# A change to a kernel

A Trainium2 kernel in Tile for eight cores. Each change is traced through the code before it is run; then its result is given, and at the end why.

## The reference

~~~python
import jax, jax.numpy as jnp
from jax import lax
import numpy as np
D_MODEL = 2048
BATCH = 1
SEQ = 256
DEPTH = 1
GRID_W = 64
D_ATTN = D_MODEL // 2
HEAD_DIM = 128
N_ATTN_HEADS = D_ATTN // HEAD_DIM
WIN_R = 8
WIN_C = 16
D_REC = D_MODEL - D_ATTN
REC_BLOCKS = 8
REC_BLOCK_W = D_REC // REC_BLOCKS
CONV_W = 4
C_RG = 8.0
D_IN_PROJ = 3 * D_ATTN + 2 * D_REC
D_FF = -(-8 * D_MODEL // (3 * 256)) * 256
D_PLE = 256
EPS = 1e-6
NEG_INF = -1e9
kernel_name = "hymba_natten_rglru_sandwich_encoder"
def rms_norm(x, g):
    x32 = x.astype(jnp.float32)
    y = x32 * lax.rsqrt(jnp.mean(x32 * x32, axis=-1, keepdims=True) + EPS)
    return (y * g.astype(jnp.float32)).astype(x.dtype)
def neighborhood_attention(q, k, v, rpb):
    B, S, H, Dh = q.shape
    rows = S // GRID_W
    kr = min(WIN_R, rows)
    cols = jnp.arange(GRID_W)
    cstart = jnp.clip(cols - WIN_C // 2, 0, GRID_W - WIN_C)
    col_ok = (cols[None, :] >= cstart[:, None]) & (cols[None, :] < cstart[:, None] + WIN_C)
    dc_idx = jnp.clip(cols[None, :] - cols[:, None] + WIN_C - 1, 0, 2 * WIN_C - 2)
    bias_col = jnp.where(col_ok[None, None], rpb.astype(jnp.float32)[:, :, dc_idx], NEG_INF)
    scale = HEAD_DIM ** -0.5
    qg = (q * scale).reshape(B, rows, GRID_W, H, Dh)
    kg = k.reshape(B, rows, GRID_W, H, Dh)
    vg = v.reshape(B, rows, GRID_W, H, Dh)
    def row_block(r):
        rstart = jnp.clip(r - kr // 2, 0, rows - kr)
        q_r = lax.dynamic_index_in_dim(qg, r, axis=1, keepdims=False)
        k_r = lax.dynamic_slice_in_dim(kg, rstart, kr, axis=1)
        v_r = lax.dynamic_slice_in_dim(vg, rstart, kr, axis=1)
        dr_idx = rstart + jnp.arange(kr) - r + WIN_R - 1
        bias = jnp.take(bias_col, dr_idx, axis=1)
        s = jnp.einsum('bqhd,bkwhd->bhkqw', q_r, k_r,
                       preferred_element_type=jnp.float32) + bias
        pr = jax.nn.softmax(s, axis=(2, 4)).astype(v.dtype)
        return jnp.einsum('bhkqw,bkwhd->bqhd', pr, v_r)
    out = lax.map(row_block, jnp.arange(rows))
    return out.transpose(1, 0, 2, 3, 4).reshape(B, S, H * Dh)
def linear_scan(a, b):
    def combine(l, r):
        return (l[0] * r[0], r[0] * l[1] + r[1])
    return lax.associative_scan(combine, (a, b), axis=1)[1]
def rglru_bidirectional(xr, conv_w, conv_b, w_a, b_a, w_i, b_i, lam):
    B, S, _ = xr.shape
    left = CONV_W // 2
    xp = jnp.pad(xr, ((0, 0), (left, CONV_W - 1 - left), (0, 0)))
    xc = conv_b + xp[:, 0:S] * conv_w[0]
    for j in range(1, CONV_W):
        xc = xc + xp[:, j:j + S] * conv_w[j]
    xb = xc.reshape(B, S, REC_BLOCKS, REC_BLOCK_W)
    r_gate = jax.nn.sigmoid(
        jnp.einsum('bsnc,zncd->zbsnd', xb, w_a).reshape(2, B, S, D_REC) + b_a[:, None, None, :])
    i_gate = jax.nn.sigmoid(
        jnp.einsum('bsnc,zncd->zbsnd', xb, w_i).reshape(2, B, S, D_REC) + b_i[:, None, None, :])
    log_a = -C_RG * r_gate.astype(jnp.float32) * jax.nn.softplus(-lam.astype(jnp.float32))[:, None, None, :]
    a = jnp.exp(log_a)
    bterm = jnp.sqrt(-jnp.expm1(2.0 * log_a)) * i_gate.astype(jnp.float32) * xc.astype(jnp.float32)[None]
    h_fwd = linear_scan(a[0], bterm[0])
    h_bwd = jnp.flip(linear_scan(jnp.flip(a[1], axis=1), jnp.flip(bterm[1], axis=1)), axis=1)
    return (h_fwd + h_bwd).astype(xr.dtype)
def setup_float32(seed: int = 0) -> dict:
    key = jax.random.key(0)
    ks = jax.random.split(key, 32)
    f32 = jnp.float32
    def nrm(k, shape, scale):
        return jax.random.normal(k, shape, f32) * scale
    def gain(k, n):
        return 1.0 + 0.02 * jax.random.normal(k, (DEPTH, n), f32)
    u = jax.random.uniform(ks[10], (DEPTH, 2, D_REC), f32, minval=0.9, maxval=0.999)
    a0 = u ** (1.0 / C_RG)
    lam = jnp.log(a0) - jnp.log1p(-a0)
    return {
        "x": nrm(ks[0], (BATCH, SEQ, D_MODEL), 1.0),
        "p": nrm(ks[1], (DEPTH, BATCH, SEQ, D_PLE), 1.0),
        "g_mix_pre": gain(ks[2], D_MODEL),
        "w_in": nrm(ks[3], (DEPTH, D_MODEL, D_IN_PROJ), D_MODEL ** -0.5),
        "rpb": nrm(ks[4], (DEPTH, N_ATTN_HEADS, 2 * WIN_R - 1, 2 * WIN_C - 1), 0.02),
        "conv_w": nrm(ks[5], (DEPTH, CONV_W, D_REC), CONV_W ** -0.5),
        "conv_b": nrm(ks[6], (DEPTH, D_REC), 0.01),
        "w_rg_a": nrm(ks[7], (DEPTH, 2, REC_BLOCKS, REC_BLOCK_W, REC_BLOCK_W), REC_BLOCK_W ** -0.5),
        "b_rg_a": nrm(ks[8], (DEPTH, 2, D_REC), 0.01),
        "w_rg_i": nrm(ks[9], (DEPTH, 2, REC_BLOCKS, REC_BLOCK_W, REC_BLOCK_W), REC_BLOCK_W ** -0.5),
        "b_rg_i": nrm(ks[11], (DEPTH, 2, D_REC), 0.01),
        "lam": lam,
        "g_attn_out": gain(ks[12], D_ATTN),
        "g_rec_out": gain(ks[13], D_REC),
        "w_out": nrm(ks[14], (DEPTH, D_ATTN + D_REC, D_MODEL), (D_ATTN + D_REC) ** -0.5),
        "g_mix_post": gain(ks[15], D_MODEL),
        "g_ffn_pre": gain(ks[16], D_MODEL),
        "w_ffn_gate": nrm(ks[17], (DEPTH, D_MODEL, D_FF), D_MODEL ** -0.5),
        "w_ffn_up": nrm(ks[18], (DEPTH, D_MODEL, D_FF), D_MODEL ** -0.5),
        "w_ffn_down": nrm(ks[19], (DEPTH, D_FF, D_MODEL), D_FF ** -0.5),
        "g_ffn_post": gain(ks[20], D_MODEL),
        "g_ple_pre": gain(ks[21], D_MODEL),
        "w_ple_gate": nrm(ks[22], (DEPTH, D_MODEL, D_MODEL), D_MODEL ** -0.5),
        "w_ple_proj": nrm(ks[23], (DEPTH, D_PLE, D_MODEL), D_PLE ** -0.5),
        "g_ple_post": gain(ks[24], D_MODEL),
    }
def reference_float32(x, p, g_mix_pre, w_in, rpb, conv_w, conv_b, w_rg_a, b_rg_a, w_rg_i, b_rg_i,
              lam, g_attn_out, g_rec_out, w_out, g_mix_post, g_ffn_pre, w_ffn_gate,
              w_ffn_up, w_ffn_down, g_ffn_post, g_ple_pre, w_ple_gate, w_ple_proj, g_ple_post):
    B, S, _ = x.shape
    h = x
    for i in range(DEPTH):
        hn = rms_norm(h, g_mix_pre[i])
        u = hn @ w_in[i]
        q, k, v, xr, yg = jnp.split(
            u, [D_ATTN, 2 * D_ATTN, 3 * D_ATTN, 3 * D_ATTN + D_REC], axis=-1)
        attn = neighborhood_attention(
            q.reshape(B, S, N_ATTN_HEADS, HEAD_DIM),
            k.reshape(B, S, N_ATTN_HEADS, HEAD_DIM),
            v.reshape(B, S, N_ATTN_HEADS, HEAD_DIM), rpb[i])
        rec = rglru_bidirectional(xr, conv_w[i], conv_b[i], w_rg_a[i], b_rg_a[i],
                                  w_rg_i[i], b_rg_i[i], lam[i]) * jax.nn.gelu(yg)
        mixed = jnp.concatenate(
            [rms_norm(attn, g_attn_out[i]), rms_norm(rec, g_rec_out[i])], axis=-1) @ w_out[i]
        h = h + rms_norm(mixed, g_mix_post[i])
        fn = rms_norm(h, g_ffn_pre[i])
        ff = (jax.nn.silu(fn @ w_ffn_gate[i]) * (fn @ w_ffn_up[i])) @ w_ffn_down[i]
        h = h + rms_norm(ff, g_ffn_post[i])
        gate = jax.nn.sigmoid(rms_norm(h, g_ple_pre[i]) @ w_ple_gate[i])
        ple = p[i] @ w_ple_proj[i]
        h = h + rms_norm(gate * ple, g_ple_post[i])
    return h
_drawn_inputs = setup_float32
def setup_float32(seed=0):
    import zlib
    import numpy as np
    out = dict(_drawn_inputs(seed))
    spreads = {}
    factors = {'rpb': 5.932,
     'b_rg_a': 31.33,
     'b_rg_i': 8.0,
     'g_attn_out': 17.079,
     'g_rec_out': 16.081,
     'g_mix_post': 3.761,
     'g_ffn_pre': 3.951,
     'g_ffn_post': 19.011,
     'g_ple_pre': 32.015,
     'g_ple_post': 25.097}
    for name, (base, spread) in spreads.items():
        noise = np.random.default_rng([zlib.crc32(name.encode()), seed]).standard_normal(out[name].shape)
        drawn = base * np.exp(spread * noise) if base else spread * noise
        out[name] = __import__('jax').numpy.asarray(drawn.astype(out[name].dtype))
    for name, factor in factors.items():
        out[name] = (out[name] * factor).astype(out[name].dtype)
    return out
def setup_inputs():
    return {k: jnp.asarray(v).astype(jnp.bfloat16) for k, v in setup_float32(0).items()}
def reference(**inputs):
    out = reference_float32(**{k: v.astype(jnp.float32) for k, v in inputs.items()})
    return jax.tree.map(lambda v: v.astype(jnp.bfloat16), out)
~~~

## The kernel

This version passes the check below. Parts that the changes do not touch are left out, as marked.

~~~python
import concourse.bass as bass
from concourse import mybir
from concourse.masks import make_identity
F32 = mybir.dt.float32
BF16 = mybir.dt.bfloat16
U16 = mybir.dt.uint16
ACT = mybir.ActivationFunctionType
ALU = mybir.AluOpType
AX = mybir.AxisListType
ALL = ("core_a", "core_b", "hbm")
EPS = 1e-6
NEG = -1e9
P = 128
D = 2048
KD = 16
FF = 704
PAD_W = 64
def input_shard_spec():
    return {
        "rpb": (None, ALL, None, None),
        "conv_w": (None, None, ALL),
        "conv_b": (None, ALL),
# ... lines 23 to 39 left out
def kernel(tc, ins, outs):
# ... lines 41 to 43 left out
    with (
# ... lines 45 to 48 left out
        tc.tile_pool(name="dram", bufs=1, space=bass.MemoryType.DRAM) as dram,
        tc.manual_schedule(),
    ):
        def pt(shape, dt, name, tag=None):
            return pers.tile(shape, dt, name=name, tag=tag or name)
        def wt(shape, dt, name, bufs=None):
            kw = {} if bufs is None else {"bufs": bufs}
            return work.tile(shape, dt, name=name, tag=name, **kw)
        def mmt(name="mm"):
            return pmm.tile([P, 512], F32, name=name, tag="mm")
        def trt(name="tr"):
            return ptr.tile([P, 1024], BF16, name=name, tag="tr")
        def smt(name="sm"):
            return ptr.tile([P, 512], F32, name=name, tag="tr")
        def after(inst, first, sync=True):
            cls = mybir.DependencyClass.Sync if sync else mybir.DependencyClass.NoSync
            tc.add_manual_dep(inst.ins, first.ins.name, mybir.DependencyInfo(cls, mybir.DependencyReason.DATA),
                              reason="order by hand")
# ... lines 67 to 70 left out
        e2 = [pt([P, 8, W2], BF16, f"e2_{t}") for t in range(2)]
        e3 = [[pt([P, 8, 3, P], BF16, f"e3_{t}{c}") for c in range(2)] for t in range(2)]
        WH = 136
# ... lines 74 to 84 left out
        ones32 = pt([P, P], F32, "ones32")
# ... lines 86 to 92 left out
        ident32 = pt([P, P], F32, "ident32")
        nc.vector.tensor_copy(ident32[:], ident[:])
        def warm_pe(n):
            wps = mmt(name="wps")
            for _ in range(n):
                nc.tensor.matmul(wps[:], ident[:], warm[:], start=True, stop=True)
        warm_pe(3)
        issued = []
        def bulk(out_, in_, gate=None, depth=3):
            d = nc.sync.dma_start(out=out_, in_=in_)
            if len(issued) >= depth:
                after(d, issued[-depth])
            if gate is not None:
                after(d, gate)
            issued.append(d)
            return d
# ... lines 109 to 117 left out
        w_rg = pt([P, 2, 2, P], BF16, "w_rg")
        nc.gpsimd.dma_start(out=pad_sb[1:8, 0:31], in_=ins["rpb"][0, 0, 4:11, :])
        rows = pt([13, P], BF16, "rows")
        for r0, src, n in (
# ... lines 122 to 128 left out
        ):
            nc.gpsimd.dma_start(out=rows[r0:r0 + n, :], in_=src)
        pad_d = dram.tile([9, PAD_W], BF16, name="pad_d")
        nc.gpsimd.dma_start(out=pad_d[:], in_=pad_sb[:])
        nc.gpsimd.dma_start(out=w_rg[:, 0], in_=ins["w_rg_a"][0, :, 0].rearrange("z c d -> c z d"))
        nc.gpsimd.dma_start(out=w_rg[:, 1], in_=ins["w_rg_i"][0, :, 0].rearrange("z c d -> c z d"))
        grow_b = pt([16, 256], BF16, "grow_b")
        for j, name in enumerate(("g_ffn_pre", "g_ple_pre")):
            nc.gpsimd.dma_start(out=grow_b[8 * j:8 * j + 8, :], in_=ins[name][0].rearrange("(i c) -> i c", i=8))
        flip = pt([P, P], BF16, "flip")
        nc.gpsimd.memset(flip[:], 0.0)
        nc.gpsimd.affine_select(
            out=flip[:], in_=flip[:], pattern=[[1, P]], compare_op=ALU.not_equal, fill=1.0,
            base=-(P - 1), channel_multiplier=1,
        )
        mask = pt([P, 64], BF16, "mask")
        nc.gpsimd.memset(mask[:], 0.0)
        for rr in range(2):
            mq = mask[64 * rr:64 * rr + 64]
            nc.gpsimd.affine_select(
                out=mq[:, 0:48], in_=mq[:, 0:48], pattern=[[1, 48]],
                compare_op=ALU.is_ge, fill=NEG, base=8 - 63, channel_multiplier=1,
            )
            nc.gpsimd.affine_select(
                out=mq[:, 16:64], in_=mq[:, 16:64], pattern=[[-1, 48]],
                compare_op=ALU.is_gt, fill=NEG, base=63 + 8 - 16, channel_multiplier=-1,
            )
        w_in = pt([P, 5, KD, P], BF16, "w_in", "wbig")
        CH = {"xr": 3, "yg": 4, "q": 0, "k": 1, "v": 2}
        w_in_v = ins["w_in"][0].rearrange("(k p) c -> p k c", p=P)
# ... lines 159 to 168 left out
        gbc = pt([P, 5, 256], BF16, "gbc")
        bulk(gbc[:, 0], ins["g_mix_post"][0:1, :].to_broadcast([P, 256]), depth=8)
        bulk(gbc[:, 3], ins["g_ffn_pre"][0:1, bass.ds(pid * 256, 256)].to_broadcast([P, 256]), depth=8)
        ssx = pt([P, 2], F32, "ssx")
        ssq = pt([P, 2, 2], F32, "ssq")
        rx = pt([P, 2], F32, "rx")
        xT = pt([P, KD, 256], BF16, "xT")
        xfT = pt([P, KD, 256], BF16, "xfT")
        xgT = pt([P, KD, 256], BF16, "xgT", "xgo")
        bcx = pt([P, 256], F32, "bcx")
        vec = pt([P, 64], F32, "vec")
        def gcol(j, k):
            o = 16 + 24 * (k % 2) + 8 * j + k // 2
            return vec[:, o:o + 1]
        gvec = vec[:, 16:64].rearrange("p (b j) -> p b j", b=2)
        for g in range(2):
            for t in range(2):
                ps = trt("xps")
                for k in range(8):
                    kk = 8 * g + k
                    nc.tensor.transpose(ps[:, P * k:P * k + P], x_sb[t][:, P * kk:P * kk + P], ident[:])
                nc.vector.tensor_copy(
                    xT[:, 8 * g:8 * g + 8, P * t:P * t + P], ps[:].rearrange("p (k q) -> p k q", k=8))
# ... lines 192 to 196 left out
            if g == 0:
                gps = trt("gps")
                gv = grow_a[:].rearrange("j (b p) -> j b p", b=2)
                for b in range(2):
                    nc.tensor.transpose(gps[:, 8 * b:8 * b + 8], gv[:, b, :], ident[0:8, 0:8])
                nc.vector.tensor_copy(gvec[:, :, 0:8], gps[:, 0:16].rearrange("p (b j) -> p b j", b=2))
            for k in range(8 * g, 8 * g + 8):
                if k % 4 == 3:
                    nc.scalar.activation(xgT[:, k], xT[:, k], ACT.Copy, scale=gcol(0, k))
                else:
                    nc.vector.tensor_scalar_mul(xgT[:, k], xT[:, k], gcol(0, k))
        def rsqrt(dst, src):
            nc.gpsimd.tensor_tensor(dst, src, nhalf[:, 0:src.shape[1]], op=ALU.pow)
        nc.vector.scalar_tensor_tensor(ssx[:], ssq[:, 0], EPS, ssq[:, 1], op0=ALU.add, op1=ALU.add)
        rsqrt(rx[:], ssx[:])
        bias = pt([P, 384], BF16, "bias")
        base = pad_d[:]
        for rr in range(2):
            src = bass.AP(tensor=base.tensor, offset=base.offset + 16 + rr * PAD_W, ap=[[1, 64], [1, 384]])
            nc.gpsimd.dma_start(out=bias[64 * rr:64 * rr + 64, :], in_=src)
        vps = trt("vps")
        nc.tensor.transpose(vps[:, 0:13], rows[:, :], ident[0:13, 0:13])
        nc.vector.tensor_copy(vec[:, 0:13], vps[:, 0:13])
        cw = vec[:, 0:4]
# ... lines 221 to 226 left out
        def proj(ps, c, b, lo=0, hi=8):
            for i in range(lo, hi):
                k = 8 * b + i
                nc.tensor.matmul(ps[:, 0:256], w_in[:, c, k, :], xgT[:, k, :],
                                 start=(b == 0 and i == 0), stop=(b == 1 and i == 7))
        def bcast(dst_ps, r):
            dg = wt([P, P], F32, "diag")
            nc.vector.tensor_scalar_mul(dg[:], ident32[:], r)
            nc.tensor.matmul(dst_ps, ones32[:], dg[:], start=True, stop=True)
        ps_xr = mmt("ps_xr")
        proj(ps_xr, 3, 0)
        bps = smt("bps")
        for t in range(2):
            bcast(bps[:, P * t:P * t + P], rx[:, t:t + 1])
        nc.vector.tensor_copy(bcx[:], bps[:, 0:256])
        cdiag = pt([P, 4, P], BF16, "cdiag")
# ... lines 243 to 251 left out
        for j in range(4):
            nc.tensor.matmul(ps_xc[:, 0:256], cdiag[:, j], xrp[:, j:j + 256], start=(j == 0), stop=(j == 3))
        xc = pt([P, 256], BF16, "xc")
        nc.scalar.activation(xc[:], ps_xc[:, 0:256], ACT.Identity, bias=cb)
# ... lines 256 to 258 left out
        nc.vector.tensor_scalar_add(lnw[:, 1], lnw[:, 0], 1.0)
        nc.vector.tensor_scalar(lnw[:, 1], lnw[:, 1], -1.0, 1e-30, op0=ALU.add, op1=ALU.add)
        nc.vector.tensor_scalar_add(lnw[:, 2], lnw[:, 2], 1e-30)
        nc.vector.reciprocal(lnw[:, 1], lnw[:, 1])
        nc.vector.tensor_mul(lnw[:, 2], lnw[:, 2], lnw[:, 1])
        nc.vector.tensor_mul(lnw[:, 2], lnw[:, 2], lnw[:, 0])
        nc.vector.tensor_scalar(lnw[:, 3], vec[:, 9:11], -1.0, 0.0, op0=ALU.mult, op1=ALU.max)
        nc.vector.tensor_add(sp[:], lnw[:, 2], lnw[:, 3])
        sp4 = pt([P, 2], F32, "sp4")
# ... lines 268 to 272 left out
        for z in range(2):
            nc.tensor.matmul(ga[:, 256 * z:256 * z + 256], w_rg[:, 0, z], xc[:], start=True, stop=True)
        for z in range(2):
            nc.tensor.matmul(gi[:, 256 * z:256 * z + 256], w_rg[:, 1, z], xc[:], start=True, stop=True)
        proj(ps_q, 0, 1, 1, 8)
        qT = pt([P, 256], BF16, "qT")
        nc.vector.scalar_tensor_tensor(qT[:], ps_q[:, 0:256], P ** -0.5, bcx[:], op0=ALU.mult, op1=ALU.mult)
        tati = pt([P, 2, 2, 256], F32, "tati")
        ta, ti = tati[:, 0], tati[:, 1]
# ... lines 282 to 293 left out
        for t in range(2):
            nc.tensor.matmul(sc[t][:, 0:256].rearrange("p (r c) -> p r c", r=4), flip[:],
                             mask[:].rearrange("p (r c) -> p r c", r=1).to_broadcast([P, 4, 64]), start=True, stop=False)
            nc.tensor.matmul(sc[t][:, 0:256], flip[:], bias[:, 128 - 128 * t:384 - 128 * t], start=False, stop=False)
        proj(ps_k, 1, 1)
        a2 = pt([P, 2, 256], F32, "a2")
        for z in range(2):
            nc.vector.tensor_mul(a2[:, z], aa[:, z], aa[:, z])
            nc.vector.scalar_tensor_tensor(th[:, z], a2[:, z], 1.0, th[:, z], op0=ALU.add, op1=ALU.mult)
        kT = pt([P, 256], BF16, "kT")
        nc.vector.tensor_mul(kT[:], ps_k[:, 0:256], bcx[:])
        nc.vector.tensor_scalar_max(th[:], th[:], 1e-34)
        pv = [mmt(f"ps_v{t}") for t in range(2)]
        def vproj(b, t):
            for i in range(8):
                k = 8 * b + i
                nc.tensor.matmul(pv[t][:, 0:P], xgT[:, k, P * t:P * t + P], w_in[:, 2, k, :],
                                 start=(k == 0), stop=(k == KD - 1))
        vproj(0, 0)
        for t in range(2):
            nc.tensor.matmul(sc[t][:, 0:256], qT[:, P * t:P * t + P], kT[:], start=False, stop=True)
        vproj(0, 1)
        vproj(1, 0)
# ... lines 317 to 321 left out
        for t in range(2):
            s = sc[t][:, 0:256]
            nc.vector.tensor_reduce(mx[:, t, 0:1], s, axis=AX.X, op=ALU.max, negate=True)
            nc.scalar.activation(pb[t][:], s, ACT.Exp, bias=mx[:, t, 0:1], accum_out=mx[:, t, 1:2])
        for z in range(2):
            nc.vector.scalar_tensor_tensor(ti[:, z], ti[:, z], 1.0, xc[:], op0=ALU.add, op1=ALU.mult)
        rs = pt([P, 2], F32, "rs")
        nc.vector.reciprocal(rs[:], mx[:, :, 1])
# ... lines 330 to 336 left out
        for kt in range(2):
            for t in range(2):
                nc.tensor.transpose(ptp[:, 256 * kt + P * t:256 * kt + P * t + P], pb[t][:, P * kt:P * kt + P], ident[:])
        nc.vector.tensor_copy(pT[:].rearrange("p a b -> p (a b)"), ptp[:, 0:512])
        proj(ps_yg, 4, 0, 4, 8)
        ao = mmt("ps_ao")
        for kt in range(2):
            nc.tensor.matmul(ao[:, 0:256], vsb[:, kt], pT[:, kt], start=(kt == 0), stop=(kt == 1))
        nc.scalar.activation(th[:], th[:], ACT.Sqrt, scale=0.25)
        hf = pt([P, 2, 256], F32, "hf")
        nc.vector.tensor_mul(ti[:, 0], ti[:, 0], th[:, 0])
        nc.gpsimd.tensor_tensor(ti[:, 1], ti[:, 1], th[:, 1], op=ALU.mult)
        sq = pt([P, 2, 256], BF16, "sq")
        pay_a = pt([P, W1], BF16, "pay_a")
        pay_r = pt([P, W1], BF16, "pay_r")
        def tok_stats(pay, sqv, name):
            st = smt(name)
            for t in range(2):
                nc.tensor.matmul(st[:, t:t + 1], sqv[:, P * t:P * t + P], ones[:], start=True, stop=True)
            return nc.vector.tensor_scalar_add(pay[:, 256:260].bitcast(F32), st[:, 0:2], EPS / 8)
        nc.scalar.activation(sq[:, 0], ao[:, 0:256], ACT.Square)
        nc.scalar.activation(pay_a[:, 0:256], ao[:, 0:256], ACT.Copy, scale=vec[:, 11:12])
        proj(ps_yg, 4, 1, 0, 2)
        nc.vector.tensor_tensor_scan(hf[:, 0], aa[:, 0], ti[:, 0], 0.0, op0=ALU.mult, op1=ALU.add)
        tok_stats(pay_a, sq[:, 0], "st_a")
        proj(ps_yg, 4, 1, 2, 8)
        sent_a = nc.vector.tensor_tensor_scan(hf[:, 1, ::-1], aa[:, 1, ::-1], ti[:, 1, ::-1], 0.0, op0=ALU.mult, op1=ALU.add)
        yg = pt([P, 256], F32, "yg")
        nc.vector.tensor_mul(yg[:], ps_yg[:, 0:256], bcx[:])
# ... lines 366 to 374 left out
        NS = 2 + 2 + 2 + 4 + 3 + 2 + 3
        with tc.collective(
            replica_groups=[list(range(8))], shared_outs=[b[:] for b in shared], sems=NS
        ) as cc:
            nsem = [0]
            def bcast_all(dst, src):
                sem = cc.sems[nsem[0]]
                nsem[0] += 1
                inc = cc.remote_dma_broadcast_einops(
                    dst.bitcast(U16), src.bitcast(U16), remote_sem=sem, repeat="R p f -> S p R f")
                cc.wait_inc(sem, inc, acquire=[dst])
            bcast_all(e1a[:], pay_a[:])
            bcast_all(e1r[:], pay_r[:])
            gps = trt("gps2")
            gv = grow_b[:].rearrange("j (b p) -> j b p", b=2)
            for b in range(2):
                nc.tensor.transpose(gps[:, 16 * b:16 * b + 16], gv[:, b, :], ident[0:16, 0:16])
            nc.vector.tensor_copy(gvec[:, :, 8:24], gps[:, 0:32].rearrange("p (b j) -> p b j", b=2))
            ra = pt([P, 2], F32, "ra")
            rr_ = pt([P, 2], F32, "rr_")
            def branch_stats(e, r):
                st = wt([P, 2], F32, "st_e1")
                nc.vector.tensor_reduce(
                    st[:], e[:, :, 256:260].bitcast(F32).rearrange("p r s -> p s r"), axis=AX.X, op=ALU.add
                )
                rsqrt(r[:], st[:])
            xf_ops = []
            for k in range(KD):
                if k == 12:
                    branch_stats(e1a, ra)
                xf_ops.append(nc.vector.tensor_scalar_mul(xfT[:, k], xT[:, k], gcol(1, k)))
            branch_stats(e1r, rr_)
            def xple(ks):
                for k in ks:
                    nc.vector.tensor_scalar_mul(xT[:, k], xT[:, k], gcol(2, k))
            gate = xf_ops[4]
            wgu = [pt([P, KD, FF], BF16, f"wgu{j}") for j in range(2)]
            CHK = ((0, 384), (384, 704))
            WV = [ins[n][0].rearrange("(k p) c -> p k c", p=P) for n in ("w_ffn_gate", "w_ffn_up")]
            for c, (lo, hi) in enumerate(CHK):
                for g in range(4):
                    for w, v in zip(wgu, WV):
                        early = c == 0 and g == 0 and w is wgu[0]
                        bulk(w[:, 4 * g:4 * g + 4, lo:hi], v[:, 4 * g:4 * g + 4, lo:hi], sent_a if early else gate)
            for j, name in ((1, "g_ffn_post"), (2, "g_ple_post")):
                bulk(gbc[:, j], ins[name][0:1, :].to_broadcast([P, 256]))
            bulk(gbc[:, 4], ins["g_ple_pre"][0:1, bass.ds(pid * 256, 256)].to_broadcast([P, 256]))
            wdn = pt([P, 8, 6, 256], BF16, "wdn", "wbig")
            wd_v = ins["w_ffn_down"][0].rearrange("(r f) c -> f r c", r=8)
# ... lines 424 to 439 left out
            h2_loc = pt([P, 2, 256], BF16, "h2_loc", "rec")
            ssh = pt([P, 2], F32, "ssh")
            rh = pt([P, 2], F32, "rh")
            bcs = pt([P, 2, P], F32, "bcs", "aa")
            rmf = pt([P, 4], F32, "rmf")
            pay2 = [pt([P, W2], BF16, f"pay2_{t}") for t in range(2)]
            pay4 = [pt([P, W2], BF16, "pay4_0"), pt([P, 2, WH], BF16, "pay4_1")]
            rt = pt([P, 4, 2, P], F32, "rt", "tati")
            for pay_ in (*pay2, pay4[0]):
                nc.gpsimd.memset(pay_[:, 262:264].bitcast(F32), EPS / 8)
            nc.gpsimd.memset(pay4[1][:, :, 134:136].bitcast(F32), EPS / 16)
            ps_o = [[mmt(f"ps_o{a}{t}") for t in range(2)] for a in range(2)]
            for a, e in ((0, e1a), (1, e1r)):
                for t in range(2):
                    for i in range(8):
                        nc.tensor.matmul(ps_o[a][t][:, 0:256], e[:, i, P * t:P * t + P], w_out[:, a, i],
                                         start=(i == 0), stop=(i == 7))
            def send_elem(m, gp, gb, res, mgt, st):
                n = m.shape[1]
                mp = wt([P, 256], BF16, "mp")[:, 0:n]
                nc.vector.tensor_mul(mp, m, gp)
                nc.vector.tensor_mul(mgt, m, gb)
                j1 = wt([P, 256], BF16, "jb")
                nc.scalar.activation(j1[:, 0:n], m, ACT.Square, scale=D ** -0.5, accum_out=st[:, 0:1])
                j2 = wt([P, 256], F32, "jf", bufs=4)
                nc.vector.tensor_tensor_reduce(
                    out=j2[:, 0:n], in0=res, in1=mgt, scale=2.0 / D, scalar=0.0, op0=ALU.mult, op1=ALU.add,
                    accum_out=st[:, 1:2])
                return mp
            def send_tr(mp):
                tp = trt("tp")
                for b in range(mp.shape[1] // P):
                    nc.tensor.transpose(tp[:, P * b:P * b + P], mp[:, P * b:P * b + P], ident[:])
                return tp
            def send_end(tp, mgt, pay, st, dst):
                n = mgt.shape[1]
                j3 = wt([P, 256], BF16, "jb")
                nc.scalar.activation(j3[:, 0:n], mgt, ACT.Square, scale=D ** -0.5, accum_out=st[:, 2:3])
                nc.vector.tensor_copy(pay[:, 0:n], tp[:, 0:n])
                bcast_all(dst, pay)
            def sums_of(pay, n):
                return pay[:, n:n + 8].bitcast(F32)
            mts = []
            for t in range(2):
                mt = wt([P, 256], F32, "jf", bufs=4)
                nc.scalar.activation(mt[:], ps_o[0][t][:, 0:256], ACT.Copy, scale=ra[:, t:t + 1])
                mts.append(mt)
            def out_elem(t):
                m = wt([P, 256], F32, "m")
                nc.vector.scalar_tensor_tensor(m[:], ps_o[1][t][:, 0:256], rr_[:, t:t + 1], mts[t][:], op0=ALU.mult, op1=ALU.add)
                return send_elem(m[:], gpp[:, 0], gbc[:, 0], x_loc[:, t], mg[:, t], sums_of(pay2[t], 256))
            def gu(ps, lhs, w, lo, hi, ks, total=16, first=0):
                for n_, k in enumerate(ks):
                    nc.tensor.matmul(ps[:, 0:hi - lo], lhs(k), w[:, k, lo:hi],
                                     start=(first + n_ == 0), stop=(first + n_ == total - 1))
            KS = list(range(KD))
            def gu2(pair, lhs, c, ks, first=0):
                lo, hi = CHK[c]
                for n_, k in enumerate(ks):
                    for w, po in zip(wgu, pair):
                        nc.tensor.matmul(po[:, 0:hi - lo], lhs(k), w[:, k, lo:hi],
                                         start=(first + n_ == 0), stop=(first + n_ == KD - 1))
            xf = [lambda k, t=t: xfT[:, k, P * t:P * t + P] for t in range(2)]
            ef = [lambda k, t=t: e2[t][:, k // 2, P * (k % 2):P * (k % 2) + P] for t in range(2)]
            mp0 = out_elem(0)
            tp0 = send_tr(mp0)
            send_end(tp0, mg[:, 0], pay2[0][:], sums_of(pay2[0], 256), e2[0][:])
            mp1 = out_elem(1)
            p1 = (mmt("p1g"), mmt("p1u"))
            gu2(p1, xf[0], 0, KS[:4])
            tp1 = send_tr(mp1)
            send_end(tp1, mg[:, 1], pay2[1][:], sums_of(pay2[1], 256), e2[1][:])
            gu2(p1, xf[0], 0, KS[4:12], 4)
            acc = pt([P, 1280], F32, "acc", "xgo")
            sums = [acc[:, 384 * j:384 * j + 384] for j in range(2)]
            c1 = [acc[:, 768 + 256 * t:1024 + 256 * t] for t in range(2)]
            xple(range(KD))
            wpg = pt([P, KD, 256], BF16, "wpg", "wog")
            wpg_v = ins["w_ple_gate"][0].rearrange("(k p) c -> p k c", p=P)
            for q in range(2):
                bulk(wpg[:, 8 * q:8 * q + 8], wpg_v[:, 8 * q:8 * q + 8])
            def sums_view(e):
                n = 256 if len(e.shape) == 3 else P
                v = e[:].rearrange("p r (h c) -> p r h c", h=1) if len(e.shape) == 3 else e[:]
                return v[:, :, :, n:n + 8].bitcast(F32).rearrange("p r h s -> p s r h")
            def recv_stats(ev, ss_old, ss_new, r_new, rm):
                st = wt([P, 4], F32, "st_e2")
                nc.vector.tensor_reduce(st[:, 0:1], ev[:, 0:4:3], axis=AX.XYZ, op=ALU.add)
                rsqrt(rm, st[:, 0:1])
                nc.vector.tensor_reduce(st[:, 1:3], ev[:, 1:3], axis=AX.XY, op=ALU.add)
                u = wt([P, 1], F32, "u")
                nc.vector.scalar_tensor_tensor(u[:], st[:, 2:3], rm, st[:, 1:2], op0=ALU.mult, op1=ALU.add)
                nc.vector.scalar_tensor_tensor(ss_new, u[:], rm, ss_old, op0=ALU.mult, op1=ALU.add)
                g = wt([P, 1], F32, "guard")
                nc.vector.tensor_scalar_max(g[:], ss_new, EPS)
                rsqrt(r_new, g[:])
            late0 = pt([P, 2, 2, 3, P], BF16, "late0", "xo0")
            late1 = pt([P, 2, FF], BF16, "late1", "xo1")
            act = [late1[:, t] for t in range(2)]
            pay3 = [[late0[:, t, c] for c in range(2)] for t in range(2)]
            for t in range(2):
                nc.gpsimd.memset(pay3[t][1][64:128, 2, :], 0.0)
            recv_stats(sums_view(e2[0]), ssx[:, 0:1], ssh[:, 0:1], rh[:, 0:1], rmf[:, 0:1])
            recv_stats(sums_view(e2[1]), ssx[:, 1:2], ssh[:, 1:2], rh[:, 1:2], rmf[:, 1:2])
            p2 = (mmt("p2g"), mmt("p2u"))
            gu2(p2, ef[0], 0, KS[:8])
            gu2(p2, ef[0], 0, KS[8:12], 8)
            gu2(p1, xf[0], 0, KS[12:], 12)
            for a_, b_ in zip(sums, p1):
                nc.scalar.copy(a_, b_[:, 0:384])
            bc = smt("ps_bc")
            for t in (1, 0):
                bcast(bc[:, P * t:P * t + P], rmf[:, t:t + 1])
            nc.scalar.copy(bcs[:, 1], bc[:, P:2 * P])
            nc.scalar.copy(bcs[:, 0], bc[:, 0:P])
            gu2(p2, ef[0], 0, KS[12:], 12)
            def form(t, cs):
                for c in cs:
                    tmp = rt[:, c % 4]
                    nc.vector.tensor_mul(tmp, e2[t][:, c, 0:256].rearrange("p (b q) -> p b q", b=2),
                                         bcs[:, t:t + 1].to_broadcast([P, 2, P]))
                    dst = xfT[:, 2 * c:2 * c + 2, P * t:P * t + P]
                    nc.vector.tensor_add(dst, dst, tmp)
            def gate_up(t, c, g, u):
                n = CHK[c][1] - CHK[c][0]
                lo, hi = CHK[c]
                sg = wt([P, 384], F32, "sg")
                nc.scalar.activation(sg[:, 0:n], g, ACT.Silu, scale=rh[:, t:t + 1])
                nc.vector.scalar_tensor_tensor(act[t][:, lo:hi], u, rh[:, t:t + 1], sg[:, 0:n], op0=ALU.mult, op1=ALU.mult)
            def act_tr(t, c):
                tp = trt("tp3")
                if c == 0:
                    av = act[t][:, 0:384].rearrange("q (p j) -> q j p", j=3)
                    for j in range(3):
                        nc.tensor.transpose(tp[:, P * j:P * j + P], av[:, j, :], ident[:])
                    nc.vector.tensor_copy(pay3[t][0].rearrange("p a b -> p (a b)"), tp[:, 0:384])
                else:
                    av = act[t][:, 384:640].rearrange("q (p j) -> q j p", j=2)
                    for j in range(2):
                        nc.tensor.transpose(tp[:, P * j:P * j + P], av[:, j, :], ident[:])
                    nc.tensor.transpose(tp[0:64, 256:384], act[t][:, 640:704], ident[:])
                    nc.vector.tensor_copy(pay3[t][1][:, 0:2].rearrange("p a b -> p (a b)"), tp[:, 0:256])
                    nc.vector.tensor_copy(pay3[t][1][0:64, 2], tp[0:64, 256:384])
                bcast_all(e3[t][c][:].rearrange("p r j q -> p r (j q)"), pay3[t][c].rearrange("p j q -> p (j q)"))
            form(1, range(8))
            q10 = (mmt("ps_g"), mmt("ps_u"))
            gu2(q10, xf[1], 0, range(12))
            for a_, b_ in zip(sums, p2):
                nc.vector.scalar_tensor_tensor(a_, b_[:, 0:384], rmf[:, 0:1], a_, op0=ALU.mult, op1=ALU.add)
            gate_up(0, 0, sums[0], sums[1])
            form(0, range(2))
            act_tr(0, 0)
            form(0, range(2, 8))
            gu2(q10, xf[1], 0, range(12, KD), 12)
            q01 = (mmt("ps_g"), mmt("ps_u"))
            gu2(q01, xf[0], 1, range(KD))
            gate_up(1, 0, q10[0][:, 0:384], q10[1][:, 0:384])
            nc.vector.tensor_mul(gpp[:, 1], gbc[:, 1], gbc[:, 4])
            pay2b = [pt([P, 256], BF16, f"pay2b{t}", tg) for t, tg in enumerate(("pay_a", "pay_r"))]
            dl = []
            for t in range(2):
                d = pt([P, 256], BF16, f"dl{t}", ("qT", "kT")[t])
                nc.vector.scalar_tensor_tensor(d[:], mg[:, t], rmf[:, t:t + 1], gbc[:, 4], op0=ALU.mult, op1=ALU.mult)
                dl.append(d)
                nc.vector.scalar_tensor_tensor(h_loc[:, t], mg[:, t], rmf[:, t:t + 1], x_loc[:, t], op0=ALU.mult, op1=ALU.add)
            act_tr(1, 0)
            q11 = (mmt("ps_g"), mmt("ps_u"))
            gu2(q11, xf[1], 1, range(8))
            gate_up(0, 1, q01[0][:, 0:320], q01[1][:, 0:320])
            act_tr(0, 1)
            gu2(q11, xf[1], 1, range(8, KD), 8)
            gate_up(1, 1, q11[0][:, 0:320], q11[1][:, 0:320])
            ssh2 = pt([P, 2], F32, "ssh2")
            rh2 = pt([P, 2], F32, "rh2")
            SEQ = [(0, r, j, P) for r in range(8) for j in range(3)]
            SEQ += [(1, r, j, P) for r in range(8) for j in range(2)] + [(1, r, 2, 64) for r in range(8)]
            def down(ps, t, lo, hi, cols=slice(0, 256)):
                for n_ in range(lo, hi):
                    c, r, j, kk = SEQ[n_]
                    nc.tensor.matmul(ps[:, 0:cols.stop - cols.start], e3[t][c][0:kk, r, j], wdn[0:kk, r, 3 * c + j, cols],
                                     start=(n_ == 0), stop=(n_ == 47))
            def resid(t):
                dst = xT[:, :, P * t:P * t + P].rearrange("p (r b) q -> p r b q", b=2)
                nc.vector.tensor_add(dst, dst, e2b[t][:, :, 0:256].rearrange("p r (b q) -> p r b q", b=2))
            ps_d = mmt("ps_d0")
            ps_dh = [mmt(f"ps_d1{h}") for h in range(2)]
            down(ps_d, 0, 0, 16)
            act_tr(1, 1)
            for t in range(2):
                tp = send_tr(dl[t])
                nc.scalar.copy(pay2b[t][:], tp[:, 0:256])
                bcast_all(e2b[t][:, :, 0:256], pay2b[t][:])
            pTt = pt([P, 2, 256], BF16, "pTt", "pT")
            pps = trt("pps")
            for t in range(2):
                pv_ = p_sb[:, t].rearrange("q (p b) -> q b p", b=2)
                for b in range(2):
                    nc.tensor.transpose(pps[:, 256 * b + P * t:256 * b + P * t + P], pv_[:, b, :], ident[:])
            nc.vector.tensor_copy(pTt[:].rearrange("p a b -> p (a b)"), pps[:, 0:512])
            down(ps_d, 0, 16, 40)
            ple = [pt([P, 256], F32, f"ple{t}", tg) for t, tg in enumerate(("yg", "y2"))]
            pl = mmt("ps_ple")
            for t in range(2):
                for b in range(2):
                    nc.tensor.matmul(pl[:, 256 * t:256 * t + 256], pTt[:, b, P * t:P * t + P], wpp[:, b],
                                     start=(b == 0), stop=(b == 1))
            for t in range(2):
                nc.scalar.mul(ple[t][:], pl[:, 256 * t:256 * t + 256], 0.5)
            down(ps_d, 0, 40, 48)
            H = [slice(P * h, P * h + P) for h in range(2)]
# ... lines 650 to 655 left out
            def elem1(h):
                return send_elem(ps_dh[h][:, 0:P], gpp[:, 1, H[h]], gbc[:, 1, H[h]], h_loc[:, 1, H[h]], fg[:, 1, H[h]],
                                 sums_of(pay4[1][:, h], P))
            def end1(tp, h):
                send_end(tp, fg[:, 1, H[h]], pay4[1][:, h], sums_of(pay4[1][:, h], P), e4[1][:, :, h])
# ... lines 661 to 667 left out
            pay6 = [pt([P, 1, 260], BF16, "pay6_0"), pt([P, 2, 132], BF16, "pay6_1")]
            nc.gpsimd.memset(pay6[0][:, :, 258:260].bitcast(F32), EPS / 8)
            nc.gpsimd.memset(pay6[1][:, :, 130:132].bitcast(F32), EPS / 16)
            e6v = [e6[0][:].rearrange("p r (h c) -> p r h c", h=1)[:, :, :, 0:260],
                   e6[1][:].rearrange("p r (h c) -> p r h c", h=2)]
            def ple_mm(ps, lhs, ks, cols=slice(0, 256), first=0):
                for n_, k in enumerate(ks):
                    nc.tensor.matmul(ps[:, 0:cols.stop - cols.start], lhs(k), wpg[:, k, cols],
                                     start=(first + n_ == 0), stop=(first + n_ == KD - 1))
            xp = [lambda k, t=t: xT[:, k, P * t:P * t + P] for t in range(2)]
            ep = [lambda k: e4[0][:, k // 2, P * (k % 2):P * (k % 2) + P], lambda k: e4[1][:, k // 2, k % 2, 0:P]]
            def ple_a(t):
                recv_stats(sums_view(e4[t]), ssh[:, t:t + 1], ssh2[:, t:t + 1], rh2[:, t:t + 1], rmf[:, 2 + t:3 + t])
                rmh = wt([P, 1], F32, "rmh")
                nc.vector.tensor_scalar_mul(rmh[:], rmf[:, 2 + t:3 + t], 0.5)
                nc.vector.scalar_tensor_tensor(h2_loc[:, t], fg[:, t], rmf[:, 2 + t:3 + t], h_loc[:, t], op0=ALU.mult, op1=ALU.add)
                bcast_all(e5[t], h2_loc[:, t])
                return rmh
            def ple_b(t, ps, rmh, h, cols):
                n = cols.stop - cols.start
                s = wt([P, 256], F32, "jf", bufs=4)[:, 0:n]
                nc.vector.scalar_tensor_tensor(s, ps[:, 0:n], rmh[:], c1[t][:, cols], op0=ALU.mult, op1=ALU.add)
                tg = wt([P, 256], F32, "jf", bufs=4)[:, 0:n]
                nc.scalar.activation(tg, s, ACT.Tanh, scale=rh2[:, t:t + 1])
                return tg
            def ple_c(t, tg, h, cols):
                n = cols.stop - cols.start
                z = wt([P, 256], F32, "m")[:, 0:n]
                nc.vector.scalar_tensor_tensor(z, tg, 1.0, ple[t][:, cols], op0=ALU.add, op1=ALU.mult)
                j4 = wt([P, 256], BF16, "jb")
                nc.scalar.activation(j4[:, 0:n], z, ACT.Square, scale=D ** -0.5,
                                     accum_out=pay6[t][:, h, n:n + 2].bitcast(F32))
                nc.vector.tensor_mul(pay6[t][:, h, 0:n], z, gbc[:, 2, cols])
                bcast_all(e6v[t][:, :, h], pay6[t][:, h])
            F = slice(0, 256)
# ... lines 703 to 705 left out
            end1(tp2, 1)
            ple_mm(pp[0], xp[0], range(4, KD), F, 4)
            nc.scalar.mul(c1[0], pp[0][:, 0:256], 0.5)
            rmh0 = ple_a(0)
            pq0 = mmt("ps_q0")
            ple_mm(pq0, ep[0], range(KD))
            ple_mm(pp[1], xp[1], range(KD))
            tg0 = ple_b(0, pq0, rmh0, 0, F)
            nc.scalar.mul(c1[1], pp[1][:, 0:256], 0.5)
            ple_c(0, tg0, 0, F)
            pq1 = [mmt(f"ps_q1{h}") for h in range(2)]
            for h in range(2):
                ple_mm(pq1[h], ep[1], range(0, KD, 2), H[h])
            rmh1 = ple_a(1)
            for h in range(2):
                ple_mm(pq1[h], ep[1], range(1, KD, 2), H[h], 8)
            tgs = [ple_b(1, pq1[h], rmh1, h, H[h]) for h in range(2)]
            for h in range(2):
                ple_c(1, tgs[h], h, H[h])
            o_all = pt([P, 2, 8, 256], BF16, "o_all", "xgo")
            for t in range(2):
                n = 256 // e6v[t].shape[2]
                st = wt([P, 1], F32, "st_e6")
                nc.vector.tensor_reduce(st[:], e6v[t][:, :, :, n:n + 4].bitcast(F32), axis=AX.XYZ, op=ALU.add)
                rz = wt([P, 1], F32, "rz")
                rsqrt(rz[:], st[:])
                o = o_all[:, t].rearrange("p r (h c) -> p r h c", c=n)
# ... lines 733 to 742 left out
~~~

## The check

Each version is built for the chip and then run in the instruction-level simulator with its race detector on. The run must end, and the outputs must be finite and agree with the reference within bounds. A version can fail by a data race, a semaphore race, a deadlock, NaN or inf, wrong values, a read of memory that it has not written, or a refusal by the build. The simulator fills memory that was never written with NaN and refuses most reads of bytes that still belong to an earlier tile. Tile gives a tile its slot at its first write; tiles of one tag take their slots in the order in which the code first writes them, while other ready work may be reordered; a deadlock over slots is found when the kernel is built.

## Change 1, to the kernel above

~~~diff
--- before.py
+++ after.py
@@ -522,11 +522,13 @@
                 n = 256 if len(e.shape) == 3 else P
                 v = e[:].rearrange("p r (h c) -> p r h c", h=1) if len(e.shape) == 3 else e[:]
                 return v[:, :, :, n:n + 8].bitcast(F32).rearrange("p r h s -> p s r h")
-            def recv_stats(ev, ss_old, ss_new, r_new, rm):
+            def recv_stats(ev, ss_old, ss_new, r_new, rm, early=None):
                 st = wt([P, 4], F32, "st_e2")
                 nc.vector.tensor_reduce(st[:, 0:1], ev[:, 0:4:3], axis=AX.XYZ, op=ALU.add)
                 rsqrt(rm, st[:, 0:1])
                 nc.vector.tensor_reduce(st[:, 1:3], ev[:, 1:3], axis=AX.XY, op=ALU.add)
+                if early is not None:
+                    early()
                 u = wt([P, 1], F32, "u")
                 nc.vector.scalar_tensor_tensor(u[:], st[:, 2:3], rm, st[:, 1:2], op0=ALU.mult, op1=ALU.add)
                 nc.vector.scalar_tensor_tensor(ss_new, u[:], rm, ss_old, op0=ALU.mult, op1=ALU.add)
@@ -539,27 +541,34 @@
             pay3 = [[late0[:, t, c] for c in range(2)] for t in range(2)]
             for t in range(2):
                 nc.gpsimd.memset(pay3[t][1][64:128, 2, :], 0.0)
-            recv_stats(sums_view(e2[0]), ssx[:, 0:1], ssh[:, 0:1], rh[:, 0:1], rmf[:, 0:1])
-            recv_stats(sums_view(e2[1]), ssx[:, 1:2], ssh[:, 1:2], rh[:, 1:2], rmf[:, 1:2])
+            bc = [smt("ps_bc") for t in range(2)]
+            dgs = {}
+            def bcast_rm(t):
+                def make():
+                    dgs[t] = wt([P, P], F32, "diag")
+                    nc.vector.tensor_scalar_mul(dgs[t][:], ident32[:], rmf[:, t:t + 1])
+                return make
+            def bcast_end(t):
+                nc.tensor.matmul(bc[t][:, 0:P], ones32[:], dgs[t][:], start=True, stop=True)
+                nc.scalar.copy(bcs[:, t], bc[t][:, 0:P])
+            for t in range(2):
+                recv_stats(sums_view(e2[t]), ssx[:, t:t + 1], ssh[:, t:t + 1], rh[:, t:t + 1], rmf[:, t:t + 1], bcast_rm(t))
             p2 = (mmt("p2g"), mmt("p2u"))
-            gu2(p2, ef[0], 0, KS[:8])
-            gu2(p2, ef[0], 0, KS[8:12], 8)
+            gu2(p2, ef[0], 0, KS[:9])
+            bcast_end(1)
+            bcast_end(0)
+            gu2(p2, ef[0], 0, KS[9:12], 9)
             gu2(p1, xf[0], 0, KS[12:], 12)
             for a_, b_ in zip(sums, p1):
                 nc.scalar.copy(a_, b_[:, 0:384])
-            bc = smt("ps_bc")
-            for t in (1, 0):
-                bcast(bc[:, P * t:P * t + P], rmf[:, t:t + 1])
-            nc.scalar.copy(bcs[:, 1], bc[:, P:2 * P])
-            nc.scalar.copy(bcs[:, 0], bc[:, 0:P])
             gu2(p2, ef[0], 0, KS[12:], 12)
-            def form(t, cs):
+            def form(t, cs, eng=nc.vector, o=0):
                 for c in cs:
-                    tmp = rt[:, c % 4]
-                    nc.vector.tensor_mul(tmp, e2[t][:, c, 0:256].rearrange("p (b q) -> p b q", b=2),
-                                         bcs[:, t:t + 1].to_broadcast([P, 2, P]))
+                    tmp = rt[:, o + c % 2]
+                    eng.tensor_tensor(tmp, e2[t][:, c, 0:256].rearrange("p (b q) -> p b q", b=2),
+                                      bcs[:, t:t + 1].to_broadcast([P, 2, P]), op=ALU.mult)
                     dst = xfT[:, 2 * c:2 * c + 2, P * t:P * t + P]
-                    nc.vector.tensor_add(dst, dst, tmp)
+                    eng.tensor_tensor(dst, dst, tmp, op=ALU.add)
             def gate_up(t, c, g, u):
                 n = CHK[c][1] - CHK[c][0]
                 lo, hi = CHK[c]
@@ -581,16 +590,19 @@
                     nc.vector.tensor_copy(pay3[t][1][:, 0:2].rearrange("p a b -> p (a b)"), tp[:, 0:256])
                     nc.vector.tensor_copy(pay3[t][1][0:64, 2], tp[0:64, 256:384])
                 bcast_all(e3[t][c][:].rearrange("p r j q -> p r (j q)"), pay3[t][c].rearrange("p j q -> p (j q)"))
-            form(1, range(8))
+            form(1, range(5))
+            form(0, (6, 7), nc.gpsimd, 2)
             q10 = (mmt("ps_g"), mmt("ps_u"))
-            gu2(q10, xf[1], 0, range(12))
+            gu2(q10, xf[1], 0, range(14))
             for a_, b_ in zip(sums, p2):
                 nc.vector.scalar_tensor_tensor(a_, b_[:, 0:384], rmf[:, 0:1], a_, op0=ALU.mult, op1=ALU.add)
+            form(1, range(5, 7))
             gate_up(0, 0, sums[0], sums[1])
-            form(0, range(2))
+            form(1, range(7, 8))
+            form(0, range(1))
             act_tr(0, 0)
-            form(0, range(2, 8))
-            gu2(q10, xf[1], 0, range(12, KD), 12)
+            form(0, range(1, 6))
+            gu2(q10, xf[1], 0, range(14, KD), 14)
             q01 = (mmt("ps_g"), mmt("ps_u"))
             gu2(q01, xf[0], 1, range(KD))
             gate_up(1, 0, q10[0][:, 0:384], q10[1][:, 0:384])
~~~

### Trace

**Step 1. Hunks in order.**
- Hunk 1: `recv_stats` gains `early`, called after the two reductions and before `u`. It touches no buffer by itself.
- Hunk 2a: the single `bc = smt("ps_bc")` becomes two tiles of tag `tr`. Two `diag` tiles (work pool, `[P, P]` F32) are written from `early`; `bcast_end` holds the matmul and the ScalarE copy into `bcs[:, t]`.
- Hunk 2b: the p2 matmuls are cut at `KS[:9]`, `KS[9:12]`, `KS[12:]`, with the broadcasts moved between the first two.
- Hunk 2c: `form` gains `eng` and `o`; the scratch index goes from `c % 4` to `o + c % 2`; the operations become `tensor_tensor`.
- Hunk 3: `form(1, range(8))` is split into `range(5)`, `range(5, 7)`, `range(7, 8)`. `form(0, (6, 7))` moves to GpSimd. The first q10 part grows from `range(12)` to `range(14)`. `form(0, ...)` is split as 0 and 1 to 5.

**Step 2. `early` and the diagonals.** Is `rmf[:, t]` written before `tensor_scalar_mul(dgs[t][:], ident32[:], rmf[:, t:t + 1])`? `rsqrt(rm, st[:, 0:1])` writes `rm = rmf[:, t:t + 1]` on GpSimd, and `early()` stands two calls later. The read is traced after the write, so Tile adds the wait. All operands are SBUF F32. The remaining reads of `st` and `rm` are unchanged. This access is sound.

**Step 3. Slots of `diag`.** Both diagonals are written, t=0 then t=1, before either is read; `bcast_end(1)` reads `dgs[1]` first and `bcast_end(0)` reads `dgs[0]` second. With one slot, the write of `dgs[1]` would need `dgs[0]` released by a PE matmul queued behind one that needs `dgs[1]`: a cycle. With two slots there is none. The work pool's default `bufs` is in the left-out lines, so its count cannot be read. The call `wt([P, 256], F32, "jf", bufs=4)` shows that four is an exception, but fixes no default. No fault can be asserted here.

**Step 4. Slots of `tr`.** `bc[0]` and `bc[1]` are made together, but a slot is given at the first write. The writes come as `bc[1]`, ScalarE copy, `bc[0]`, ScalarE copy. Each tile's last reader precedes the next one's first write, so even one slot would serve. The next `tr` tile is `tp3` in `act_tr(0, 0)`, later still. ScalarE may read `bc[1]` while PE writes `bc[0]` only if they hold separate slots; two live PSUM tiles never share a bank. No conflict follows.

**Step 5. The p2 chain.** The pieces are k = 0..8 (first=0), 9..11 (first=9) and 12..15 (first=12). `start` is true only at index 0 and `stop` only at 12+3=15. The broadcast matmuls between them write another bank, so their `start=True` clears nothing of p2: the Trainium skill limits the cleared zero region to the bank that holds the output. The chain is whole.

**Step 6. `form` on GpSimd.** The inputs are `e2[0][:, c, 0:256]`, `bcs[:, 0:1]` broadcast to `[P, 2, P]`, `rt` and `xfT`, all in SBUF; the ban on PSUM for GpSimd is not touched. GpSimd with `o=2` and c = 6, 7 uses `rt[:, 2]` and `rt[:, 3]`. VectorE uses `rt[:, 0]` and `rt[:, 1]`. The sets are disjoint, and re-use within one engine is tracked. `bcs[:, 0]` is written by `bcast_end(0)` earlier in the code.

Does it disturb p1, which needs the raw `xfT` for t=0 at k = 12..15? `gu2(p1, xf[0], 0, KS[12:], 12)` comes before `form(0, (6, 7), nc.gpsimd, 2)`, so the add waits for those reads. For q01, formed chunks are c = 6, 7 (GpSimd), 0, and 1..5: all eight before `gu2(q01, xf[0], 1, range(KD))`. Token tile 0 is complete.

**Step 7. `form` for token tile 1 against q10.** Does every k read by q10 have its formed value? One `form` chunk c writes `xfT[:, 2 * c:2 * c + 2, P * t:P * t + P]`.

In code order:
- `form(1, range(5))`: c = 0..4, so k = 0..9 become formed.
- `gu2(q10, xf[1], 0, range(14))`: reads `xfT[:, k, 128:256]` for k = 0..13.
- `form(1, range(5, 7))`: c = 5, 6, so k = 10..13 become formed.
- `form(1, range(7, 8))`: k = 14, 15.
- `gu2(q10, xf[1], 0, range(14, KD), 14)`: reads k = 14, 15.

First trip, k=0: formed by c=0, good. Middle trip, k=9: formed by c=4, good. At k=10 the last earlier write of `xfT[:, 10, 128:256]` is `nc.vector.tensor_scalar_mul(xfT[:, k], xT[:, k], gcol(1, k))`, that is, x times the FFN gain without the received residual. The same holds for k = 11, 12 and 13. At k = 14, 15 the values are formed.

**Step 8. Could ordering rescue it?** Tile takes dependencies from the traced order. The matmul at k=10 stands before the add at c=5, so the pair is write-after-read: the add waits for the matmul. The bytes are initialised and the access is ordered, so there is no race, no NaN and no unwritten read. The result is deterministic and stale. The previous code ran `form(1, range(8))` ahead of the whole of q10, so there every k was formed.

Is there a later correction for q10, as for tile 0? For tile 0 the `sums` line adds `rmf[:, 0:1]` times p2, which covers the e2 part. For tile 1, `gate_up(1, 0, q10[0][:, 0:384], q10[1][:, 0:384])` uses q10 directly. Nothing adds the missing part.

**Step 9. Size of the error.** q10 is the gate and up product for tokens 128 to 255, columns 0..383 of the 704 held by each core. The added term is the normalised mixed output times `g_mix_post` (scaled by 3.761), larger than x, which is drawn with unit spread. Four of sixteen K blocks lose it, about a quarter of its contraction. `rh[:, 1]` is still the norm of the full h. Over half the FFN columns for those tokens thus carry errors of tens of per cent. Then `ff` is normalised and multiplied by `g_ffn_post` near 19, so the output moves strongly. q11 runs after all chunks are formed and is correct, which leaves the mix wrong.

**Step 10. Deadlock around the split.** VectorE holds `form(1, range(5, 7))` until q10's matmuls at k = 10..13 finish; PE needs only k ≤ 9 formed for its own order and otherwise old data, so it proceeds. `gate_up(0, 0)` needs p2, which is earlier on PE. The later q10 piece needs `form(1, range(7, 8))`, which waits for nothing on PE after the first q10 part. No cycle appears.

**Step 11. Weighing.** The stale read of k = 10..13 by q10 is certain on every schedule and finite. The only rival is the slot count of `diag`, which the left-out lines decide and which would show at the build; printed code gives no sign of it. The forecast is wrong values in rows 128 to 255.

Verdict before the run: it gives wrong values (chance of passing: 3 in 100).

### Result

The version gave wrong values.

~~~text
AssertionError: relative error 3.576262e-01 > 2e-2
assert 0.3576261974129807 < 0.02
~~~

## Trying a fix

Step 7 found this fault: `gu2(q10, xf[1], 0, range(14))` reads k = 10 to 13 before `form(1, range(5, 7))`. Those stale operands give the finite relative error 0.3576 against the bound 0.02. The q10 chain must read those four blocks after that `form`.

~~~diff
--- before.py
+++ after.py
@@ -594,8 +594,9 @@
             form(0, (6, 7), nc.gpsimd, 2)
             q10 = (mmt("ps_g"), mmt("ps_u"))
-            gu2(q10, xf[1], 0, range(14))
+            gu2(q10, xf[1], 0, range(10))
             for a_, b_ in zip(sums, p2):
                 nc.vector.scalar_tensor_tensor(a_, b_[:, 0:384], rmf[:, 0:1], a_, op0=ALU.mult, op1=ALU.add)
             form(1, range(5, 7))
+            gu2(q10, xf[1], 0, range(10, 14), 10)
             gate_up(0, 0, sums[0], sums[1])
             form(1, range(7, 8))
~~~

The q10 pieces become k = 0 to 9, 10 to 13 and 14 to 15, each after its `form`, with one `start` and one `stop`. The middle piece waits for VectorE, whose `sums` lines wait only for p2, earlier on TensorE, so no cycle appears. No tile is added and the slots already passed the build. The remaining risk is a numerical fault elsewhere that the large error hid. Chance of passing: 93 in 100.

The patched version passed the check.

The pass confirms that the four late blocks were the failure, and that behind them stood no second error large enough to exceed the bounds; the patched version was not run on a chip. The patch cures the fault. It gives up the uncut piece of fourteen blocks; `form(1, range(7))` ahead of q10 would keep it. The forecast's "wait only for p2" is false: the `sums` lines also read `rmf[:, 0:1]` and the copies of p1, both earlier work too.

## Why change 1 failed

Tile takes dependencies from the order of the code: an in-place add written after a matmul is a later write and waits for it, so the matmul gets the old, initialised value. Before the change `form(1, range(8))` stood ahead of the whole q10 chain. The order is fixed by the program, so a chip would read the same old blocks; it was not run there.

The trace in hindsight. The forecast of wrong values was right. Steps 7 and 8 decided it and hold: the first excludes formed values for the late blocks, the second excludes both a race and a later correction.

Step 3 left the slots of `diag` open because the pool's default is left out. The first result already settles that: the build went through, and the patched version keeps the same two diagonals. The "tens of per cent" in step 9 was an estimate for the FFN columns, while the message measures the checked output, so it does not confirm that estimate directly.

To carry over. When an in-place update is split into pieces around a matmul chain that reads the buffer, convert each piece's chunk range to the chain's index and check that every index whose new value the chain needs has already been updated in code order. A chain may read old values where a later term makes up the difference, as p1 does with p2.
